# Two-layer sequence trunk: an mLSTM block followed by dilated local attention

A Trainium2 kernel in Tile, and a series of changes to it. Each change is traced through the code, then its result is given.

Four groups of 512 tokens pass through the mLSTM layer (`a_in`, `a_out`) and the projections of the second layer (`b_in`); after the last `a_out`, `pa.close()` frees pool `ap`, pool `bp` opens, and the last `b_in`, attention and the output follow. `project` loads each weight piece into `wraw`, splits it into high and low halves in `wh` and `wl`, and accumulates three matmuls per piece into each of four PSUM banks, which the Vector and Scalar engines evacuate while Pool takes products held in SBUF. `side` is a list of generators: each `pump()` advances `side[0]` by one step, so mLSTM and attention work is traced between the matmuls in a fixed code order. Tile derives all waits from that order and grants each tile a slot of its tag at its first write. The Trainium skill (SBUF — State Buffer) gives a partition 224 KiB, of which about 208 KiB are usable after the descriptor scratch.

## The inputs

The reference program's inputs, by name, type and shape:

~~~text
x: float32 [1, 2048, 1024]
p: float32 [2, 1, 2048, 256]
norm_a: float32 [1, 1024]
w_in_a: float32 [1, 1024, 4104]
conv_a: float32 [1, 4, 1024]
b_gate_a: float32 [1, 8]
hnorm_a: float32 [1, 1024]
w_out_a: float32 [1, 1024, 1024]
norm_kv: float32 [1024]
w_kv: float32 [1024, 1024]
knorm: float32 [128]
norm_b: float32 [1, 1024]
w_in_b: float32 [1, 1024, 2048]
qnorm_b: float32 [1, 128]
w_out_b: float32 [1, 512, 1024]
ple_norm: float32 [2, 1024]
w_ple_gate: float32 [2, 1024, 1024]
w_ple: float32 [2, 256, 1024]
~~~

## The kernel

This version passes the check below.

~~~python
from contextlib import ExitStack
import concourse.bass as bass
import concourse.tile as tile
from concourse import bass_utils, mybir
from concourse.masks import make_identity
from concourse._compat import with_exitstack
F32 = mybir.dt.float32
F32R = mybir.dt.float32r
BF16 = mybir.dt.bfloat16
AF = mybir.ActivationFunctionType
ALU = mybir.AluOpType
P = 128
SEQ = 2048
DM = 1024
T = 512
NT = T // P
NG = SEQ // T
KD = DM // P
NH = 4
DV = 256
EPS = 1e-6
ZN = 344
BIG = 1.0e30
PRE = 400
@with_exitstack
def trunk_kernel(ctx: ExitStack, tc: tile.TileContext, I: dict, O: dict, upto: int = 9):
    nc = tc.nc
    out = O["out"]
    const = ctx.enter_context(tc.tile_pool(name="const", bufs=1))
    dram = ctx.enter_context(tc.tile_pool(name="dram", bufs=1, space=bass.MemoryType.DRAM))
    psum = ctx.enter_context(tc.tile_pool(name="psum", bufs=8, space=bass.MemoryType.PSUM))
    wp = ctx.enter_context(tc.tile_pool(name="wp", bufs=1))
    xp = ctx.enter_context(tc.tile_pool(name="xp", bufs=12))
    tm = ctx.enter_context(tc.tile_pool(name="tm", bufs=2))
    sm = ctx.enter_context(tc.tile_pool(name="sm", bufs=2))
    def bank():
        return psum.tile([P, 512], F32, name="bank", tag="bank")
    ident = const.tile([P, P], F32, name="ident")
    make_identity(nc, ident)
    ones = const.tile([P, P], F32, name="ones")
    nc.vector.memset(ones, 1.0)
    mhalf = const.tile([P, 4], F32, name="mhalf")
    nc.vector.memset(mhalf, -0.5)
    gam = const.tile([P, 6, KD], F32, name="gam")
    nc.sync.dma_start(gam, I["gam"])
    G_A, G_H, G_KV, G_B, G_P = 0, 1, 2, 3, 4
    convw = const.tile([P, KD, 4], F32, name="convw")
    nc.sync.dma_start(convw, I["conv"])
    bgate = const.tile([P, 8], F32, name="bgate")
    nc.sync.dma_start(bgate, I["bgate"].broadcast_to([P, 8]))
    qkg = const.tile([P, 2, P], F32, name="qkg")
    nc.sync.dma_start(qkg, I["qkg"].broadcast_to([P, 2 * P]).rearrange("p (a d) -> p a d", a=2))
    masks = const.tile([P, 3, P], F32, name="masks")
    nc.sync.dma_start(masks, I["masks"])
    def scratch(name, shape):
        return O[name] if name in O else dram.tile(shape, F32, name=name)
    h2d = scratch("h2d", [NG, KD, P, T])
    kd = scratch("kd", [SEQ, 512])
    vd = scratch("vd", [SEQ, 512])
    qd = scratch("qd", [SEQ, 1536])
    zd = scratch("zd", [SEQ, 512])
    o1d = scratch("o1d", [SEQ, 520])
    o2d = scratch("o2d", [SEQ, 520])
    rowd = dram.tile([NG * NT, NH, 2, P], F32, name="rowd")
    def split(dst_h, dst_l, src, scale):
        nc.scalar.mul(dst_h, src, scale)
        if isinstance(scale, float) and scale == 1.0:
            nc.vector.tensor_tensor(dst_l, src, dst_h.bitcast(F32), op=ALU.subtract)
        else:
            nc.vector.scalar_tensor_tensor(
                dst_l, src, scale, dst_h.bitcast(F32), op0=ALU.mult, op1=ALU.subtract)
    def raw_piece(src, n):
        raw = wp.tile([P, n], F32, name="wraw", tag="wraw", bufs=5)
        nc.sync.dma_start(raw, src)
        return raw
    side = []
    def pump():
        while side:
            try:
                next(side[0])
                return
            except StopIteration:
                side.pop(0)
    def drain():
        while side:
            pump()
    def weights(src, n, scale):
        raw = raw_piece(src, n)
        wh = wp.tile([P, n], F32R, name="wh", tag="wh", bufs=5)
        wl = wp.tile([P, n], F32R, name="wl", tag="wl", bufs=5)
        split(wh, wl, raw, scale)
        return wh, wl
    def project(src, n, nk, X, feat, scale=None, hooks={}, order=None):
        acc = [bank() for _ in range(NT)]
        order = order or range(nk)
        for step, k in enumerate(order):
            xh, xl = X[k]
            sc = 1.0 if scale is None else scale if isinstance(scale, float) else scale[:, k:k + 1]
            with tc.high_priority(offset=PRE):
                wh, wl = weights(src[k], n, sc)
            for i in range(NT):
                cs = slice(i * P, (i + 1) * P)
                for j, (w, x) in enumerate(((wh, xh), (wl, xh), (wh, xl))):
                    first = step == 0 and j == 0
                    last = step == nk - 1 and j == 2
                    if feat:
                        nc.tensor.matmul(acc[i], w[:, cs], x, start=first, stop=last)
                    else:
                        nc.tensor.matmul(acc[i][:, :n], x[:, cs], w, start=first, stop=last)
            if step in hooks:
                hooks[step]()
            pump()
        return acc
    def new_x():
        return (xp.tile([P, T], F32R, name="xh", tag="xh"), xp.tile([P, T], F32R, name="xl", tag="xl"))
    def transposed(tiles, nk, scale, order=None):
        X = {}
        for k in order or range(nk):
            tp = bank()
            for t in range(NT):
                nc.tensor.transpose(tp[:, t * P:(t + 1) * P], tiles[t][:, k * P:(k + 1) * P], ident)
            X[k] = new_x()
            split(*X[k], tp, scale[:, k:k + 1] if scale is not None else 1.0)
        return X
    def rsqrt(dst, src, mul, n):
        t = sm.tile([P, 4], F32, name="rsq", tag="rsq", bufs=4)
        nc.vector.tensor_scalar(t[:, :n], src, mul, EPS, op0=ALU.mult, op1=ALU.add)
        nc.gpsimd.tensor_tensor(dst, t[:, :n], mhalf[:, :n], op=ALU.pow)
    def sumsq(dst, src):
        jk = sm.tile([P, 512], BF16, name="jk", tag="jk", bufs=1)
        n = src.shape[-1]
        nc.scalar.activation(jk[:, :n], src, AF.Square, accum_out=dst)
    def pj(n=512):
        return sm.tile([P, n], F32, name="pj", tag="pj", bufs=8)
    def squares(acc, k, src):
        if k == 0:
            nc.scalar.activation(acc, src, AF.Square)
        else:
            sq = sm.tile([P, T], F32, name="sq", tag="sq", bufs=2)
            nc.scalar.activation(sq, src, AF.Square)
            nc.gpsimd.tensor_tensor(acc, acc, sq, op=ALU.add)
    def new_acc():
        return sm.tile([P, T], F32, name="acc", tag="acc", bufs=2)
    def token_rstd(acc):
        ps = bank()
        for t in range(NT):
            nc.tensor.matmul(ps[:, t:t + 1], acc[:, t * P:(t + 1) * P], ones[:, 0:1], start=True, stop=True)
        r = sm.tile([P, NT], F32, name="rst", tag="rst", bufs=4)
        rsqrt(r, ps[:, 0:NT], 1.0 / DM, NT)
        return r
    def row_rstd(rst):
        ps = bank()
        for t in range(NT):
            dg = sm.tile([P, P], F32, name="dg", tag="dg", bufs=1)
            nc.vector.tensor_scalar_mul(dg, ident, rst[:, t:t + 1])
            nc.tensor.matmul(ps[:, t * P:(t + 1) * P], ones, dg, start=True, stop=True)
        rb = sm.tile([P, T], F32, name="rb", tag="rb", bufs=1)
        nc.scalar.copy(rb, ps)
        return rb
    def tok(g):
        return slice(g * T, (g + 1) * T)
    def mix_out(src, nk, X, res, l, order=None):
        h = tm.tile([P, KD, T], F32, name="h", tag="v", bufs=1)
        for k in range(KD):
            nc.sync.dma_start(h[:, k], res[k])
        sq = new_acc()
        X2 = []
        for grp in range(2):
            acc = project(src[grp], 512, nk, X, True, order=order)
            for i in range(NT):
                k = grp * NT + i
                nc.vector.tensor_tensor(h[:, k], acc[i], h[:, k], op=ALU.add)
                X2.append(new_x())
                split(*X2[k], h[:, k], gam[:, G_P + l, k:k + 1])
                squares(sq, k, h[:, k])
        return h, X2, sq
    def ple(l, g, h, X, sq, done):
        pT = []
        for k in range(2):
            with tc.high_priority(offset=PRE):
                praw = raw_piece(I["pT"][l, g, k], T)
                pT.append(new_x())
                split(*pT[k], praw, 1.0)
        st = {}
        hooks = {4: lambda: st.update(r=token_rstd(sq)), 6: lambda: st.update(rb=row_rstd(st["r"]))}
        for grp in range(2):
            acc = project(I["w_pg"][l, grp], 512, 8, X, True, hooks=hooks if grp == 0 else {})
            rb = st["rb"]
            ths = []
            for i in range(NT):
                th = pj()
                nc.vector.tensor_tensor(th, acc[i], rb, op=ALU.mult)
                nc.scalar.activation(th, th, AF.Tanh, scale=0.5)
                ths.append(th)
            acc = project(I["w_p"][l, grp], 512, 2, pT, True, 0.5)
            for i in range(NT):
                k = grp * NT + i
                nc.vector.scalar_tensor_tensor(ths[i], ths[i], 1.0, acc[i], op0=ALU.add, op1=ALU.mult)
                nc.vector.tensor_tensor(h[:, k], h[:, k], ths[i], op=ALU.add)
                done(k, h[:, k])
    pa = ExitStack()
    ap = pa.enter_context(tc.tile_pool(name="ap", bufs=1))
    tail = ap.tile([P, KD, 3], F32, name="tail")
    nc.vector.memset(tail, 0.0)
    cstate = ap.tile([P, NH, DV + 1], F32, name="cstate")
    nc.vector.memset(cstate, 0.0)
    mcar = ap.tile([NH, 1], F32, name="mcar")
    nc.vector.memset(mcar, 0.0)
    CQK = 0.25 * P ** -0.5
    def a_in(g):
        X = []
        sq = new_acc()
        for k in range(KD):
            with tc.high_priority(offset=PRE):
                raw = raw_piece(I["xT"][g, k], T)
                X.append(new_x())
                split(*X[k], raw, gam[:, G_A, k:k + 1])
                squares(sq, k, raw)
        st = {}
        hooks = {1: lambda: st.update(r=token_rstd(sq)), 4: lambda: st.update(rb=row_rstd(st["r"]))}
        qk = ap.tile([P, 2 * NH, T], F32, name="qk", tag="qk", bufs=1)
        for s, seg in enumerate(("q", "k")):
            acc = project(I["w_" + seg], 512, 8, X, True, hooks=hooks if s == 0 else {})
            rst, rb = st["r"], st["rb"]
            for i in range(NH):
                ct = s * NH + i
                u = pj(T + 3)
                nc.vector.tensor_copy(u[:, 0:3], tail[:, ct])
                nc.vector.tensor_tensor(u[:, 3:], acc[i], rb, op=ALU.mult)
                nc.vector.tensor_copy(tail[:, ct], u[:, T:])
                cv = pj()
                nc.vector.tensor_scalar_mul(cv, u[:, 0:T], convw[:, ct, 0:1])
                for j in range(1, 4):
                    nc.vector.scalar_tensor_tensor(
                        cv, u[:, j:j + T], convw[:, ct, j:j + 1], cv, op0=ALU.mult, op1=ALU.add)
                nc.scalar.activation(u[:, 0:T], cv, AF.Tanh, scale=0.5)
                nc.vector.scalar_tensor_tensor(qk[:, ct], u[:, 0:T], 1.0, cv, op0=ALU.add, op1=ALU.mult)
        half = sm.tile([P, NT], F32, name="halfa", tag="halfa", bufs=2)
        nc.vector.tensor_scalar_mul(half, rst, 0.5)
        z = ap.tile([P, NT, DM], F32, name="z", tag="z", bufs=1)
        ga = sm.tile([P, NT, 8], F32, name="ga", tag="ga", bufs=2)
        def zproj(grp):
            acc = project(I["w_z"][grp], ZN, 8, X, False)
            w = ZN if grp < 2 else ZN - 8
            c0 = grp * ZN
            for t in range(NT):
                nc.scalar.activation(z[:, t, c0:c0 + w], acc[t][:, :w], AF.Tanh, scale=half[:, t:t + 1])
                nc.vector.scalar_tensor_tensor(
                    z[:, t, c0:c0 + w], z[:, t, c0:c0 + w], 1.0, acc[t][:, :w], op0=ALU.add, op1=ALU.mult)
                if grp == 2:
                    nc.vector.scalar_tensor_tensor(
                        ga[:, t], acc[t][:, w:ZN], rst[:, t:t + 1], bgate, op0=ALU.mult, op1=ALU.add)
        zproj(2)
        log_forget(ga)
        pre = []
        side.extend(mlstm_pre(pre, qk, t, g * NT + t, ga[:, t]) for t in range(NT))
        v = tm.tile([P, NT, NH, DV + 1], F32, name="v", tag="v", bufs=1)
        nc.vector.memset(v[:, :, :, DV:], 1.0)
        for grp in range(2):
            acc = project(I["w_v"][grp], 512, 8, X, False)
            for t in range(NT):
                nc.scalar.mul(v[:, t, 2 * grp:2 * grp + 2, 0:DV],
                              acc[t].rearrange("p (h d) -> p h d", h=2), rst[:, t:t + 1])
        o = ap.tile([P, NT, DM], F32, name="o", tag="qk", bufs=1)
        def seq(hp):
            side.extend(mlstm(pre[t], v[:, t], o[:, t], rst[:, t:t + 1], hp) for t in range(NT))
        for grp in range(2):
            if grp == 1:
                drain()
                seq(0)
            acc = project(I["w_o"][grp], 512, 8, X, False)
            cs = slice(grp * 512, grp * 512 + 512)
            for t in range(NT):
                nc.scalar.activation(o[:, t, cs], acc[t], AF.Tanh, scale=half[:, t:t + 1])
                nc.gpsimd.tensor_scalar_add(o[:, t, cs], o[:, t, cs], 1.0)
        drain()
        seq(1)
        zproj(0)
        drain()
        def times(c0, c1):
            for t in range(NT):
                nc.vector.tensor_tensor(z[:, t, c0:c1], z[:, t, c0:c1], o[:, t, c0:c1], op=ALU.mult)
        times(0, ZN)
        times(2 * ZN, DM)
        zproj(1)
        times(ZN, 2 * ZN)
        return z
    def log_forget(ga):
        f = ga[:, :, 4:8]
        def st(name):
            return sm.tile([P, NT, NH], F32, name=name, tag=name, bufs=1)
        e, s, s2, pl = st("ge"), st("gs"), st("gs2"), st("gp")
        nc.vector.scalar_tensor_tensor(e, f, -1.0, f, op0=ALU.mult, op1=ALU.max)
        nc.scalar.activation(e, e, AF.Exp, scale=-1.0)
        nc.vector.tensor_scalar_add(s, e, 2.0)
        nc.vector.reciprocal(s, s)
        nc.vector.tensor_tensor(s, s, e, op=ALU.mult)
        nc.vector.tensor_tensor(s2, s, s, op=ALU.mult)
        nc.vector.tensor_scalar_mul(pl, s2, 1.0 / 17.0)
        for n in (15, 13, 11, 9, 7, 5, 3):
            nc.vector.scalar_tensor_tensor(pl, pl, 1.0 / n, s2, op0=ALU.add, op1=ALU.mult)
        nc.vector.scalar_tensor_tensor(pl, pl, 1.0, s, op0=ALU.add, op1=ALU.mult)
        nc.vector.tensor_scalar_min(f, f, 0.0)
        nc.vector.scalar_tensor_tensor(f, pl, -2.0, f, op0=ALU.mult, op1=ALU.add)
    def ml():
        return ap.tile([P, NH, P], F32, name="ml", tag="ml", bufs=13)
    def mlstm_pre(pre, qk, t, n, ga):
        ts_ = slice(t * P, (t + 1) * P)
        pg = bank()
        nc.tensor.transpose(pg[0:NH, 0:P], ga[:, 0:4], ident)
        nc.tensor.transpose(pg[0:NH, P:2 * P], ga[:, 4:8], ident)
        def rt(name):
            return ap.tile([NH, P], F32, name=name, tag=name, bufs=1)
        b, a, wr, gr = rt("rb_"), rt("ra_"), rt("rw_"), rt("rg_")
        rows = ap.tile([NH, 2, P], F32, name="rows", tag="rows", bufs=1)
        A, IR = rows[:, 0], rows[:, 1]
        nc.vector.tensor_tensor_scan(b, ones[0:NH], pg[0:NH, P:2 * P], 0.0, op0=ALU.mult, op1=ALU.add)
        nc.vector.tensor_tensor(a, pg[0:NH, 0:P], b, op=ALU.subtract)
        nc.vector.tensor_tensor_scan(A, ones[0:NH], a, mcar, op0=ALU.mult, op1=ALU.max)
        nc.vector.tensor_scalar(IR, A, mcar, None, op0=ALU.subtract)
        nc.scalar.activation(IR, IR, AF.Exp, scale=-1.0)
        nc.sync.dma_start(rowd[n], rows)
        br = ap.tile([P, NH, 2, P], F32, name="br", tag="br", bufs=2)
        nc.sync.dma_start(br.rearrange("p h a s -> p (h a s)"),
                          rowd[n:n + 1].rearrange("n h a s -> n (h a s)").broadcast_to([P, NH * 2 * P]))
        nc.vector.tensor_scalar(wr, a, A[:, P - 1:P], None, op0=ALU.subtract)
        nc.scalar.activation(wr, wr, AF.Exp)
        nc.vector.tensor_tensor(gr, A, b, op=ALU.add)
        nc.vector.tensor_copy(mcar, gr[:, P - 1:P])
        nc.vector.tensor_scalar_max(gr, gr, -88.0)
        nc.scalar.activation(gr, gr, AF.Exp, scale=-1.0)
        yield
        yield
        cp = bank()
        for j, r in enumerate((a, wr, gr)):
            nc.tensor.transpose(cp[:, j * NH:(j + 1) * NH], r, ident[0:NH, 0:NH])
        cols = sm.tile([P, 3, NH], F32, name="cols", tag="cols", bufs=5)
        nc.vector.tensor_copy(cols, cp[:, :3 * NH].rearrange("p (n h) -> p n h", n=3))
        AB, IB = br[:, :, 0], br[:, :, 1]
        kp = bank()
        for h in range(NH):
            nc.tensor.transpose(kp[:, h * P:(h + 1) * P], qk[:, NH + h, ts_], ident)
        kt = ml()
        nc.vector.scalar_tensor_tensor(
            kt, kp.rearrange("p (h s) -> p h s", h=NH), CQK,
            cols[:, 1].unsqueeze(2).broadcast_to([P, NH, P]), op0=ALU.mult, op1=ALU.mult)
        yield
        ed = ml()
        for h in range(NH):
            nc.vector.scalar_tensor_tensor(
                ed[:, h], AB[:, h], cols[:, 0, h:h + 1], masks[:, 2], op0=ALU.subtract, op1=ALU.max)
        nc.scalar.activation(ed, ed, AF.Exp, scale=-1.0)
        qi = ml()
        nc.gpsimd.tensor_tensor(qi, qk[:, 0:NH, ts_], IB, op=ALU.mult)
        dec = sm.tile([P, NH], F32, name="dec", tag="dec", bufs=5)
        nc.gpsimd.tensor_copy(dec, IB[:, :, P - 1])
        sp = bank()
        for h in range(NH):
            nc.tensor.matmul(sp[:, h * P:(h + 1) * P], qk[:, NH + h, ts_], qk[:, h, ts_], start=True, stop=True)
        wt = ml()
        nc.vector.scalar_tensor_tensor(
            wt, sp.rearrange("p (h s) -> p h s", h=NH), CQK, ed, op0=ALU.mult, op1=ALU.mult)
        pre.append((wt, qi, kt, dec, cols))
        yield
    def mlstm(pre, v, o, rst, hp):
        wt, qi, kt, dec, cols = pre
        dn = sm.tile([P, NH], F32, name="dn", tag="dn", bufs=2)
        ss = sm.tile([P, 2], F32, name="ssm", tag="ssm", bufs=2)
        for h in (2 * hp, 2 * hp + 1):
            np_ = bank()
            nc.tensor.matmul(np_[:, :DV + 1], wt[:, h], v[:, h], start=True, stop=False)
            nc.tensor.matmul(np_[:, :DV + 1], qi[:, h], cstate[:, h], start=False, stop=True)
            up = bank()
            nc.tensor.matmul(up[:, :DV + 1], kt[:, h], v[:, h], start=True, stop=True)
            nc.vector.scalar_tensor_tensor(
                cstate[:, h], cstate[:, h], dec[:, h:h + 1], up[:, :DV + 1], op0=ALU.mult, op1=ALU.add)
            nc.scalar.activation(dn[:, h:h + 1], np_[:, DV:DV + 1], AF.Abs)
            nc.vector.tensor_tensor(dn[:, h:h + 1], dn[:, h:h + 1], cols[:, 2, h:h + 1], op=ALU.max)
            nc.vector.reciprocal(dn[:, h:h + 1], dn[:, h:h + 1])
            hc = slice(h * DV, (h + 1) * DV)
            nc.vector.scalar_tensor_tensor(
                o[:, hc], np_[:, 0:DV], dn[:, h:h + 1], o[:, hc], op0=ALU.mult, op1=ALU.mult)
            sumsq(ss[:, h - 2 * hp:h - 2 * hp + 1], o[:, hc])
            yield
        rr = sm.tile([P, 2], F32, name="rr", tag="rr", bufs=4)
        rsqrt(rr, ss, 0.25 / DV, 2)
        nc.vector.tensor_scalar(rr, rr, rst, 0.25, op0=ALU.mult, op1=ALU.mult)
        for h in (2 * hp, 2 * hp + 1):
            hc = slice(h * DV, (h + 1) * DV)
            nc.vector.tensor_scalar(o[:, hc], o[:, hc], rr[:, h - 2 * hp:h - 2 * hp + 1], None, op0=ALU.mult)
    def a_out(g, y):
        order = (0, 1, 6, 7, 2, 3, 4, 5)
        X = transposed([y[:, t] for t in range(NT)], KD, gam[:, G_H], order)
        h, X, sq = mix_out(I["w_out_a"], 8, X, I["xT"][g], 0, order)
        sq2 = new_acc()
        X2 = []
        def done(k, hk):
            X2.append(new_x())
            split(*X2[k], hk, 1.0)
            squares(sq2, k, hk)
            nc.sync.dma_start(h2d[g, k], hk)
        ple(0, g, h, X, sq, done)
        return X2, sq2
    def rope_table(g, t, which):
        n = g * NT + t
        cst = sm.tile([P, P], F32, name="cst", tag="cst", bufs=2)
        nc.sync.dma_start(cst, I["cs"][n * P:(n + 1) * P, :])
        tab = sm.tile([P, 2, 2, 64], F32, name="tab", tag=f"tab{which}", bufs=(2, NT)[which])
        q = qkg[:, which].rearrange("p (a d) -> p a d", a=2)
        c, s = cst[:, 0:64], cst[:, 64:128]
        for a in range(2):
            nc.gpsimd.tensor_tensor(tab[:, 0, a], q[:, a], c, op=ALU.mult)
            nc.gpsimd.tensor_tensor(tab[:, 1, a], q[:, 1 - a], s, op=ALU.mult)
        nc.gpsimd.tensor_scalar_mul(tab[:, 1, 0], tab[:, 1, 0], -1.0)
        return tab
    def b_in(g, X, sq, late=lambda: None):
        def rows(t):
            return slice(g * T + t * P, g * T + (t + 1) * P)
        def normrope(acc, t, which, scale, dst, tab):
            ss = sm.tile([P, NH], F32, name="ssb", tag="ssb", bufs=2)
            for hh in range(NH):
                sumsq(ss[:, hh:hh + 1], acc[:, hh * P:(hh + 1) * P])
            rq = sm.tile([P, NH], F32, name="rq", tag="rq", bufs=2)
            nc.vector.tensor_scalar_mul(ss, ss, r2[:, t:t + 1])
            rsqrt(rq, ss, 1.0 / P, NH)
            nc.vector.tensor_scalar(rq, rq, rst[:, t:t + 1], scale, op0=ALU.mult, op1=ALU.mult)
            qn = pj()
            for hh in range(NH):
                nc.scalar.mul(qn[:, hh * P:(hh + 1) * P], acc[:, hh * P:(hh + 1) * P], rq[:, hh:hh + 1])
            q4 = qn.rearrange("p (h a d) -> p h a d", h=NH, a=2)
            ob, tt = pj(), pj()
            t4 = tt.rearrange("p (h a d) -> p h a d", h=NH, a=2)
            for a in range(2):
                nc.vector.tensor_tensor(
                    t4[:, :, a], q4[:, :, 1 - a], tab[:, 1:2, a].broadcast_to([P, NH, 64]), op=ALU.mult)
            nc.vector.tensor_tensor(
                ob.rearrange("p (h c) -> p h c", h=NH), qn.rearrange("p (h c) -> p h c", h=NH),
                tab[:, 0:1].rearrange("p b a d -> p b (a d)").broadcast_to([P, NH, P]), op=ALU.mult)
            nc.gpsimd.tensor_tensor(ob, ob, tt, op=ALU.add)
            nc.sync.dma_start(dst, ob)
        st = {}
        acc = project(I["w_kv"][0], 512, 8, X, False, gam[:, G_KV], hooks={5: lambda: st.update(r=token_rstd(sq))})
        rst = st["r"]
        half = sm.tile([P, NT], F32, name="halfb", tag="halfb", bufs=2)
        nc.vector.tensor_scalar_mul(half, rst, 0.5)
        r2 = sm.tile([P, NT], F32, name="r2", tag="r2", bufs=2)
        nc.vector.tensor_tensor(r2, rst, rst, op=ALU.mult)
        for t in range(NT):
            normrope(acc[t], t, 0, 1.0, kd[rows(t), :], rope_table(g, t, 0))
        acc = project(I["w_kv"][1], 512, 8, X, False, gam[:, G_KV])
        for t in range(NT):
            b = pj()
            nc.scalar.mul(b, acc[t], rst[:, t:t + 1])
            nc.sync.dma_start(vd[rows(t), :], b)
        tabs = [rope_table(g, t, 1) for t in range(NT)]
        def queries(grp):
            acc = project(I["w_in_b"][grp], 512, 8, X, False, gam[:, G_B])
            for t in range(NT):
                normrope(acc[t], t, 1, P ** -0.5, qd[rows(t), grp * 512:(grp + 1) * 512], tabs[t])
        queries(2)
        late()
        queries(1)
        queries(0)
        acc = project(I["w_in_b"][3], 512, 8, X, False, gam[:, G_B])
        for t in range(NT):
            zr, th = pj(), pj()
            nc.scalar.mul(zr, acc[t], half[:, t:t + 1])
            nc.scalar.activation(th, acc[t], AF.Tanh, scale=half[:, t:t + 1])
            nc.vector.scalar_tensor_tensor(th, th, 1.0, zr, op0=ALU.add, op1=ALU.mult)
            nc.sync.dma_start(zd[rows(t), :], th)
    for g in range(NG - 1):
        b_in(g, *a_out(g, a_in(g)))
    X, sq = a_out(NG - 1, a_in(NG - 1))
    pa.close()
    bp = ctx.enter_context(tc.tile_pool(name="bp", bufs=2))
    def strided(d, r, res, b, c0=0, c1=512):
        return d[b * P * r:(b + 1) * P * r, c0:c1].rearrange("(i r) c -> r i c", r=r)[res]
    def load(d, r, res, b, name, bufs, c0=0):
        t = bp.tile([P, 512], F32, name=name, tag=name, bufs=bufs)
        nc.sync.dma_start(t, strided(d, r, res, b, c0, c0 + 512))
        return t
    def turned(src, name, bufs, copy):
        tp = bank()
        for h in range(NH):
            nc.tensor.transpose(tp[:, h * P:(h + 1) * P], src[:, h * P:(h + 1) * P], ident)
        t = bp.tile([P, 512], F32, name=name, tag=name, bufs=bufs)
        copy(t, tp)
        return t
    def attend(grp, r, res, b, kv, prev, finish):
        kr = load(kd, r, res, b, "kr", 2)
        qr = load(qd, r, res, b, "qr", 2, grp * 512)
        if prev == "load":
            kp = load(kd, r, res, b - 1, "kr", 2)
        yield
        kv["k"] = turned(kr, "kT", 4, nc.scalar.copy)
        qT = turned(qr, "qT", 2, nc.vector.tensor_copy)
        if prev == "load":
            prev = {"k": turned(kp, "kT", 4, nc.scalar.copy), "v": load(vd, r, res, b - 1, "vt", 5)}
        kv["v"] = load(vd, r, res, b, "vt", 5)
        yield
        kvs = ([prev] if prev else []) + [kv]
        nk = len(kvs)
        n = nk * P
        mk = masks[:, 2 - nk:2].rearrange("p a k -> p (a k)")
        md = bp.tile([P, 8], F32, name="md", tag="md", bufs=4)
        nm = bp.tile([P, NH], F32, name="nm", tag="nm", bufs=2)
        prs = []
        for hp in range(2):
            h0 = 2 * hp
            sp = bank()
            for hh in range(2):
                hs = slice((h0 + hh) * P, (h0 + hh + 1) * P)
                for j in range(nk):
                    nc.tensor.matmul(sp[:, hh * n + j * P:hh * n + (j + 1) * P], qT[:, hs], kvs[j]["k"][:, hs],
                                     start=True, stop=True)
            pr = bp.tile([P, 2, 2 * P], F32, name="pr", tag="pr", bufs=4)
            prs.append(pr)
            for hh in range(2):
                h = h0 + hh
                nc.vector.tensor_tensor_reduce(
                    out=pr[:, hh, :n], in0=sp[:, hh * n:(hh + 1) * n], in1=mk,
                    scale=1.0, scalar=-3.0e38, op0=ALU.add, op1=ALU.max, accum_out=md[:, h:h + 1])
            nc.vector.tensor_scalar_mul(nm[:, h0:h0 + 2], md[:, h0:h0 + 2], -1.0)
            for hh in range(2):
                h = h0 + hh
                nc.scalar.activation(pr[:, hh, :n], pr[:, hh, :n], AF.Exp, bias=nm[:, h:h + 1],
                                     accum_out=md[:, 4 + h:5 + h])
        yield
        pTs = []
        for hp in range(2):
            tp = bank()
            for hh in range(2):
                for j in range(nk):
                    nc.tensor.transpose(tp[:, hh * n + j * P:hh * n + (j + 1) * P],
                                        prs[hp][:, hh, j * P:(j + 1) * P], ident)
            pT = bp.tile([P, 512], F32, name="pT", tag="pT", bufs=4)
            pTs.append(pT)
            (nc.scalar.copy if hp else nc.vector.tensor_copy)(pT[:, :2 * n], tp[:, :2 * n])
        yield
        op = bank()
        for h in range(NH):
            hs = slice(h * P, (h + 1) * P)
            c0 = (h % 2) * n
            for j in range(nk):
                nc.tensor.matmul(op[:, hs], pTs[h // 2][:, c0 + j * P:c0 + (j + 1) * P], kvs[j]["v"][:, hs],
                                 start=j == 0, stop=j == nk - 1)
        finish(op, md)
        yield
    def spill(od, r, res, b):
        def go(op, md):
            ot = bp.tile([P, 520], F32, name="ot", tag="ot", bufs=2)
            nc.scalar.copy(ot[:, 0:512], op)
            nc.vector.tensor_copy(ot[:, 512:], md)
            nc.sync.dma_start(strided(od, r, res, b, 0, 520), ot)
        return go
    def combine(n, y):
        rows = slice(n * P, (n + 1) * P)
        def go(op, md):
            oo = bp.tile([P, 2, 520], F32, name="oo", tag="oo", bufs=2)
            nc.sync.dma_start(oo[:, 0], o1d[rows, :])
            nc.sync.dma_start(oo[:, 1], o2d[rows, :])
            zt = bp.tile([P, 512], F32, name="zt", tag="zt", bufs=1)
            nc.sync.dma_start(zt, zd[rows, :])
            mm = bp.tile([P, NH], F32, name="mm", tag="mm", bufs=2)
            nc.vector.tensor_tensor(mm, oo[:, 0, 512:516], oo[:, 1, 512:516], op=ALU.max)
            nc.vector.tensor_tensor(mm, mm, md[:, 0:4], op=ALU.max)
            ee = bp.tile([P, 3, NH], F32, name="ee", tag="ee", bufs=2)
            nc.vector.tensor_tensor(ee[:, 0], md[:, 0:4], mm, op=ALU.subtract)
            nc.vector.tensor_tensor(
                ee[:, 1:3], oo[:, :, 512:516], mm.unsqueeze(1).broadcast_to([P, 2, NH]), op=ALU.subtract)
            nc.scalar.activation(ee, ee, AF.Exp)
            dd = bp.tile([P, 3, NH], F32, name="dd", tag="dd", bufs=2)
            nc.vector.tensor_tensor(dd[:, 0], ee[:, 0], md[:, 4:8], op=ALU.mult)
            nc.vector.tensor_tensor(dd[:, 1:3], ee[:, 1:3], oo[:, :, 516:520], op=ALU.mult)
            nc.vector.tensor_tensor(dd[:, 0], dd[:, 0], dd[:, 1], op=ALU.add)
            nc.vector.tensor_tensor(dd[:, 0], dd[:, 0], dd[:, 2], op=ALU.add)
            nc.vector.reciprocal(dd[:, 0], dd[:, 0])
            nc.vector.tensor_tensor(ee, ee, dd[:, 0:1].broadcast_to([P, 3, NH]), op=ALU.mult)
            for h in range(NH):
                hs = slice(h * P, (h + 1) * P)
                nc.scalar.mul(y[:, hs], op[:, hs], ee[:, 0, h:h + 1])
                for j in range(2):
                    nc.vector.scalar_tensor_tensor(
                        y[:, hs], oo[:, j, hs], ee[:, 1 + j, h:h + 1], y[:, hs], op0=ALU.mult, op1=ALU.add)
            nc.gpsimd.tensor_tensor(y, y, zt, op=ALU.mult)
        return go
    def staged(units):
        live = []
        units = list(units)
        while units or live:
            for u in list(live):
                try:
                    next(u)
                except StopIteration:
                    live.remove(u)
            if units:
                live.append(units.pop(0)())
                next(live[-1])
            yield
    def group1(blocks, kvs):
        return [lambda res=res, b=b: attend(
            1, 4, res, b, kvs.setdefault((res, b), {}),
            None if b == 0 else kvs.get((res, b - 1)) or "load", spill(o1d, 4, res, b))
            for res in range(4) for b in blocks]
    def group2():
        return [lambda res=res: attend(2, 16, res, 0, {}, None, spill(o2d, 16, res, 0)) for res in range(16)]
    near, ys = {}, {}
    def group0(g):
        ys[g] = [bp.tile([P, 512], F32, name="y", tag="y", bufs=6) for _ in range(NT)]
        return [lambda t=t, n=g * NT + t: attend(
            0, 1, 0, n, near.setdefault(n, {}), near.get(n - 1), combine(n, ys[g][t])) for t in range(NT)]
    side.append(staged(group1(range(3), {})))
    b_in(NG - 1, X, sq, lambda: side.append(staged(group2() + group0(0))))
    for g in range(NG):
        drain()
        X = transposed(ys[g], 4, None)
        if g + 1 < NG:
            side.append(staged((group1((3,), {}) if g == 0 else []) + group0(g + 1)))
        h, X, sq = mix_out(I["w_out_b"], 4, X, h2d[g], 1)
        ple(1, g, h, X, sq, lambda k, hk, g=g: nc.sync.dma_start(out[g, k], hk))
def layout(inputs):
    import numpy as np
    f = {k: np.asarray(v) for k, v in inputs.items()}
    d = {}
    x = f["x"].reshape(SEQ, DM)
    d["xT"] = np.ascontiguousarray(
        x.reshape(NG, T, KD, P).transpose(0, 2, 3, 1))
    p = f["p"].reshape(2, NG, T, 2, P)
    d["pT"] = np.ascontiguousarray(p.transpose(0, 1, 3, 4, 2))
    def pieces(w, n):
        k, c = w.shape
        return np.ascontiguousarray(w.reshape(k // P, P, c // n, n).transpose(2, 0, 1, 3))
    wa = f["w_in_a"][0]
    d["w_q"] = pieces(wa[:, 0:512], 512)[0]
    d["w_k"] = pieces(wa[:, 512:1024], 512)[0]
    d["w_v"] = pieces(wa[:, 1024:2048], 512)
    d["w_o"] = pieces(wa[:, 2048:3072], 512)
    d["w_z"] = pieces(wa[:, 3072:4104], ZN)
    d["w_out_a"] = pieces(f["w_out_a"][0], 512)
    d["w_pg"] = np.stack([pieces(f["w_ple_gate"][l], 512) for l in range(2)])
    d["w_p"] = np.stack([pieces(f["w_ple"][l], 512) for l in range(2)])
    d["w_kv"] = pieces(f["w_kv"], 512)
    d["w_in_b"] = pieces(f["w_in_b"][0], 512)
    d["w_out_b"] = pieces(f["w_out_b"][0], 512)
    g = np.stack([f["norm_a"][0], f["hnorm_a"][0], f["norm_kv"], f["norm_b"][0], f["ple_norm"][0], f["ple_norm"][1]])
    d["gam"] = np.ascontiguousarray(g.reshape(6, KD, P).transpose(2, 0, 1))
    d["conv"] = np.ascontiguousarray(f["conv_a"][0].reshape(4, KD, P).transpose(2, 1, 0))
    d["bgate"] = np.ascontiguousarray(f["b_gate_a"][0].reshape(1, 8))
    d["qkg"] = np.concatenate([f["knorm"], f["qnorm_b"][0]]).reshape(1, 2 * P)
    inv = (10000.0 ** (-np.arange(0, P, 2) / P)).astype(np.float32)
    ang = np.arange(SEQ, dtype=np.float32)[:, None] * inv[None, :]
    d["cs"] = np.concatenate([np.cos(ang), np.sin(ang)], axis=1)
    i, j = np.arange(P)[:, None], np.arange(P)[None, :]
    m = np.zeros((P, 3, P), np.float32)
    m[:, 0] = np.where(j >= i, 0.0, -BIG)
    m[:, 1] = np.where(j <= i, 0.0, -BIG)
    m[:, 2] = np.where(i <= j, 0.0, BIG)
    d["masks"] = m
    return d
def kernel(**inputs):
    import concourse.bacc as _bacc
    import concourse.tile as _tile
    from concourse import mybir as _mybir
    from concourse.bass_utils import run_bass_kernel_spmd as _run
    nc = _bacc.Bacc("TRN2", target_bir_lowering=False, num_devices=1)
    d = layout(inputs)
    arrays = {f"in_{k}": v for k, v in d.items()}
    args = {k: nc.dram_tensor(f"in_{k}", v.shape, _mybir.dt.from_np(v.dtype), kind="ExternalInput").ap()
            for k, v in d.items()}
    o = nc.dram_tensor("out_0", (NG, KD, P, T), _mybir.dt.float32, kind="ExternalOutput").ap()
    with _tile.TileContext(nc) as tc:
        trunk_kernel(tc, args, {"out": o})
    r = _run(nc, [arrays], core_ids=[0])
    return r.results[0]["out_0"].transpose(0, 3, 1, 2).reshape(1, SEQ, DM)
~~~

## The check

Each version is built for the chip and then run in the instruction-level simulator with its race detector on. The run must end, and the outputs must be finite and agree with the reference within bounds. A version can fail by a data race (a PSUM bank conflict among them), a semaphore race, a deadlock, NaN or inf, wrong values, a read of memory that it has not written, or a refusal by the build. The simulator fills memory that was never written with NaN and refuses most reads of bytes that still belong to an earlier tile. Tile gives a tile its slot at its first write; tiles of one tag take their slots in the order in which the code first writes them, while other ready work may be reordered; a deadlock over slots is found when the kernel is built.

## Change 1, to the kernel above

~~~diff
--- before.py
+++ after.py
@@ -43,15 +43,17 @@
     nc.vector.memset(mhalf, -0.5)
     gam = const.tile([P, 6, KD], F32, name="gam")
     nc.sync.dma_start(gam, I["gam"])
+    ready = {}
+    def constants():
+        nc.sync.dma_start(convw, I["conv"])
+        nc.sync.dma_start(bgate, I["bgate"].broadcast_to([P, 8]))
+        nc.sync.dma_start(qkg, I["qkg"].broadcast_to([P, 2 * P]).rearrange("p (a d) -> p a d", a=2))
+        nc.sync.dma_start(masks, I["masks"])
     G_A, G_H, G_KV, G_B, G_P = 0, 1, 2, 3, 4
     convw = const.tile([P, KD, 4], F32, name="convw")
-    nc.sync.dma_start(convw, I["conv"])
     bgate = const.tile([P, 8], F32, name="bgate")
-    nc.sync.dma_start(bgate, I["bgate"].broadcast_to([P, 8]))
     qkg = const.tile([P, 2, P], F32, name="qkg")
-    nc.sync.dma_start(qkg, I["qkg"].broadcast_to([P, 2 * P]).rearrange("p (a d) -> p a d", a=2))
     masks = const.tile([P, 3, P], F32, name="masks")
-    nc.sync.dma_start(masks, I["masks"])
     def scratch(name, shape):
         return O[name] if name in O else dram.tile(shape, F32, name=name)
     h2d = scratch("h2d", [NG, KD, P, T])
@@ -96,8 +98,11 @@
         for step, k in enumerate(order):
             xh, xl = X[k]
             sc = 1.0 if scale is None else scale if isinstance(scale, float) else scale[:, k:k + 1]
-            with tc.high_priority(offset=PRE):
-                wh, wl = weights(src[k], n, sc)
+            if k in ready:
+                wh, wl = ready.pop(k)
+            else:
+                with tc.high_priority(offset=PRE):
+                    wh, wl = weights(src[k], n, sc)
             for i in range(NT):
                 cs = slice(i * P, (i + 1) * P)
                 for j, (w, x) in enumerate(((wh, xh), (wl, xh), (wh, xl))):
@@ -215,7 +220,11 @@
                 raw = raw_piece(I["xT"][g, k], T)
                 X.append(new_x())
                 split(*X[k], raw, gam[:, G_A, k:k + 1])
+                if g == 0 and k < 4:
+                    ready[k] = weights(I["w_q"][k], 512, 1.0)
                 squares(sq, k, raw)
+        if g == 0:
+            constants()
         st = {}
         hooks = {1: lambda: st.update(r=token_rstd(sq)), 4: lambda: st.update(rb=row_rstd(st["r"]))}
         qk = ap.tile([P, 2 * NH, T], F32, name="qk", tag="qk", bufs=1)
@@ -229,8 +238,11 @@
                 nc.vector.tensor_tensor(u[:, 3:], acc[i], rb, op=ALU.mult)
                 nc.vector.tensor_copy(tail[:, ct], u[:, T:])
                 cv = pj()
-                nc.vector.tensor_scalar_mul(cv, u[:, 0:T], convw[:, ct, 0:1])
-                for j in range(1, 4):
+                c1 = pj()
+                nc.scalar.mul(cv, u[:, 0:T], convw[:, ct, 0:1])
+                nc.gpsimd.tensor_scalar_mul(c1, u[:, 1:1 + T], convw[:, ct, 1:2])
+                nc.gpsimd.tensor_tensor(cv, cv, c1, op=ALU.add)
+                for j in range(2, 4):
                     nc.vector.scalar_tensor_tensor(
                         cv, u[:, j:j + T], convw[:, ct, j:j + 1], cv, op0=ALU.mult, op1=ALU.add)
                 nc.scalar.activation(u[:, 0:T], cv, AF.Tanh, scale=0.5)
@@ -320,7 +332,7 @@
         nc.vector.tensor_scalar(IR, A, mcar, None, op0=ALU.subtract)
         nc.scalar.activation(IR, IR, AF.Exp, scale=-1.0)
         nc.sync.dma_start(rowd[n], rows)
-        br = ap.tile([P, NH, 2, P], F32, name="br", tag="br", bufs=2)
+        br = ap.tile([P, NH, 2, P], F32, name="br", tag="br", bufs=1)
         nc.sync.dma_start(br.rearrange("p h a s -> p (h a s)"),
                           rowd[n:n + 1].rearrange("n h a s -> n (h a s)").broadcast_to([P, NH * 2 * P]))
         nc.vector.tensor_scalar(wr, a, A[:, P - 1:P], None, op0=ALU.subtract)
@@ -405,7 +417,7 @@
         n = g * NT + t
         cst = sm.tile([P, P], F32, name="cst", tag="cst", bufs=2)
         nc.sync.dma_start(cst, I["cs"][n * P:(n + 1) * P, :])
-        tab = sm.tile([P, 2, 2, 64], F32, name="tab", tag=f"tab{which}", bufs=(2, NT)[which])
+        tab = sm.tile([P, 2, 2, 64], F32, name="tab", tag=f"tab{which}", bufs=NT)
         q = qkg[:, which].rearrange("p (a d) -> p a d", a=2)
         c, s = cst[:, 0:64], cst[:, 64:128]
         for a in range(2):
@@ -438,6 +450,7 @@
                 tab[:, 0:1].rearrange("p b a d -> p b (a d)").broadcast_to([P, NH, P]), op=ALU.mult)
             nc.gpsimd.tensor_tensor(ob, ob, tt, op=ALU.add)
             nc.sync.dma_start(dst, ob)
+        tabk = [rope_table(g, t, 0) for t in range(NT)]
         st = {}
         acc = project(I["w_kv"][0], 512, 8, X, False, gam[:, G_KV], hooks={5: lambda: st.update(r=token_rstd(sq))})
         rst = st["r"]
@@ -446,7 +459,7 @@
         r2 = sm.tile([P, NT], F32, name="r2", tag="r2", bufs=2)
         nc.vector.tensor_tensor(r2, rst, rst, op=ALU.mult)
         for t in range(NT):
-            normrope(acc[t], t, 0, 1.0, kd[rows(t), :], rope_table(g, t, 0))
+            normrope(acc[t], t, 0, 1.0, kd[rows(t), :], tabk[t])
         acc = project(I["w_kv"][1], 512, 8, X, False, gam[:, G_KV])
         for t in range(NT):
             b = pj()
@@ -548,7 +561,7 @@
         yield
     def spill(od, r, res, b):
         def go(op, md):
-            ot = bp.tile([P, 520], F32, name="ot", tag="ot", bufs=2)
+            ot = bp.tile([P, 520], F32, name="ot", tag="ot", bufs=1)
             nc.scalar.copy(ot[:, 0:512], op)
             nc.vector.tensor_copy(ot[:, 512:], md)
             nc.sync.dma_start(strided(od, r, res, b, 0, 520), ot)
@@ -583,6 +596,7 @@
                     nc.vector.scalar_tensor_tensor(
                         y[:, hs], oo[:, j, hs], ee[:, 1 + j, h:h + 1], y[:, hs], op0=ALU.mult, op1=ALU.add)
             nc.gpsimd.tensor_tensor(y, y, zt, op=ALU.mult)
+            done0.append(n)
         return go
     def staged(units):
         live = []
@@ -604,18 +618,19 @@
             for res in range(4) for b in blocks]
     def group2():
         return [lambda res=res: attend(2, 16, res, 0, {}, None, spill(o2d, 16, res, 0)) for res in range(16)]
-    near, ys = {}, {}
+    near, ys, done0 = {}, {}, []
     def group0(g):
         ys[g] = [bp.tile([P, 512], F32, name="y", tag="y", bufs=6) for _ in range(NT)]
         return [lambda t=t, n=g * NT + t: attend(
             0, 1, 0, n, near.setdefault(n, {}), near.get(n - 1), combine(n, ys[g][t])) for t in range(NT)]
     side.append(staged(group1(range(3), {})))
-    b_in(NG - 1, X, sq, lambda: side.append(staged(group2() + group0(0))))
+    b_in(NG - 1, X, sq, lambda: side.extend([iter(range(2)), staged(group2() + group0(0) + group1((3,), {}))]))
     for g in range(NG):
-        drain()
+        while len(done0) < (g + 1) * NT:
+            pump()
         X = transposed(ys[g], 4, None)
         if g + 1 < NG:
-            side.append(staged((group1((3,), {}) if g == 0 else []) + group0(g + 1)))
+            side.append(staged(group0(g + 1)))
         h, X, sq = mix_out(I["w_out_b"], 4, X, h2d[g], 1)
         ple(1, g, h, X, sq, lambda k, hk, g=g: nc.sync.dma_start(out[g, k], hk))
 def layout(inputs):
~~~

The change moves the first four `w_q` pieces, the constant loads and the `tab0` tables to new places, moves convolution work across engines, resizes `br`, `tab0` and `ot`, and replaces a `drain()` with a count in `done0`. Two things are to be checked: whether the weights held in `ready` leave enough `wh`/`wl` slots, and whether every `o1d` row is spilled before `combine` loads it.

`a_in(0)` runs `ready[k] = weights(I["w_q"][k], 512, 1.0)` for k = 0 to 3, which fills four of the five `wh` and `wl` slots. The next `project` is the one on `w_q`. Its steps 0 to 3 take `ready.pop(k)` and write no piece, and step 4 writes the fifth slot. Step 5 needs the slot of piece 0, whose twelve matmuls stand at step 0 and use no later piece; steps 6 and 7 follow likewise. Five slots suffice, and `ready` is then empty.

`combine(n)` loads `o1d` rows of block `n // 4`. Blocks 0 to 2 belong to the first `staged` entry, which ends within the 24 pumps before `late()`. Block 3 stands in the second entry; its first `qd` load falls in pump 23 after `late()`, while `queries(1)` ends at pump 8. `group0(1)` to `group0(3)` are appended behind that entry, and `pump()` exhausts `side[0]` first. Every spill therefore precedes its `combine`, and `o1d`, a `dram.tile`, carries the dependency. The delayed constant loads still stand in `a_in(0)` before the first read of `convw`, `bgate`, `qkg` or `masks`, and the 2 KiB added to `tab0` are less than the smaller `br` frees in `ap` (4 KiB) and the smaller `ot` in `bp` (2.03 KiB).

Verdict: it passes the check.

Result: the version passed the check.

## Change 2, on top of change 1

~~~diff
--- before.py
+++ after.py
@@ -332,7 +332,7 @@
         nc.vector.tensor_scalar(IR, A, mcar, None, op0=ALU.subtract)
         nc.scalar.activation(IR, IR, AF.Exp, scale=-1.0)
         nc.sync.dma_start(rowd[n], rows)
-        br = ap.tile([P, NH, 2, P], F32, name="br", tag="br", bufs=1)
+        br = ap.tile([P, NH, 2, P], F32, name="br", tag="br", bufs=2)
         nc.sync.dma_start(br.rearrange("p h a s -> p (h a s)"),
                           rowd[n:n + 1].rearrange("n h a s -> n (h a s)").broadcast_to([P, NH * 2 * P]))
         nc.vector.tensor_scalar(wr, a, A[:, P - 1:P], None, op0=ALU.subtract)
~~~

The change raises the `br` tag in `ap` from one slot to two and leaves everything else alone. Two things are to be checked: whether each `br` broadcast still reads `rowd[n]` only after `rows` has been stored there, and whether `ap` with the second `br` slot fits in SBUF beside `const`, `wp`, `xp`, `tm` and `sm`.

`nc.sync.dma_start(rowd[n], rows)` stores the rows, and the next `dma_start` broadcasts `rowd[n:n + 1]` into `br`. The Trainium skill (DMA: Bandwidth & Descriptors) states that a shared queue does not order a DMA behind the one whose bytes it reads; the completion semaphore does. `rowd` is a `dram.tile`, so its accesses are tracked and the load waits for the store. `n` is `g * NT + t`, so the 16 stores go to 16 different rows. This place holds.

Per partition, with tiles rounded up to 32 bytes, `const` takes 3.88 KiB, `wp` 30, `xp` 48, `tm` 16.06 and `sm` 38.53, of which `tab0` and `tab1` are 4 each: 136.47 KiB together.

In `ap`, `qk` and `z` take 16 KiB each, thirteen `ml` slots 26, `cstate`, `tail` and `mcar` 4.16, the four row tags 2, `rows` 1, and two `br` slots of 4 KiB make 8: 73.16 KiB. The sum is 209.63 KiB against 208, so pool `ap` cannot be placed.

Verdict: the build refuses it.

Result: the version was refused by the build.

~~~text
ValueError: Not enough space for pool "ap" with 73.15625 kb per partition, max_allocated=0 in MemoryType.SB. There was 71.375 kb per partition left
  Pool allocated at kernel.py:207
  line 687, in kernel: trunk_kernel(tc, args, {"out": o})
~~~

## Change 3, to the kernel above

~~~diff
--- before.py
+++ after.py
@@ -320,7 +320,7 @@
         nc.vector.tensor_scalar(IR, A, mcar, None, op0=ALU.subtract)
         nc.scalar.activation(IR, IR, AF.Exp, scale=-1.0)
         nc.sync.dma_start(rowd[n], rows)
-        br = ap.tile([P, NH, 2, P], F32, name="br", tag="br", bufs=2)
+        br = ap.tile([P, NH, 2, P], F32, name="br", tag="br", bufs=1)
         nc.sync.dma_start(br.rearrange("p h a s -> p (h a s)"),
                           rowd[n:n + 1].rearrange("n h a s -> n (h a s)").broadcast_to([P, NH * 2 * P]))
         nc.vector.tensor_scalar(wr, a, A[:, P - 1:P], None, op0=ALU.subtract)
@@ -405,7 +405,7 @@
         n = g * NT + t
         cst = sm.tile([P, P], F32, name="cst", tag="cst", bufs=2)
         nc.sync.dma_start(cst, I["cs"][n * P:(n + 1) * P, :])
-        tab = sm.tile([P, 2, 2, 64], F32, name="tab", tag=f"tab{which}", bufs=(2, NT)[which])
+        tab = sm.tile([P, 2, 2, 64], F32, name="tab", tag=f"tab{which}", bufs=NT)
         q = qkg[:, which].rearrange("p (a d) -> p a d", a=2)
         c, s = cst[:, 0:64], cst[:, 64:128]
         for a in range(2):
~~~

The change cuts the `br` tag from two slots to one and gives `tab0` four slots instead of two. Two things are to be checked: whether every read of one `br` tile in `mlstm_pre` precedes, in code order, the first write of the next, and whether the pools open together fit in SBUF, both while `ap` is open and while `bp` is.

The four `mlstm_pre` generators enter `side` in order, and `pump()` steps only `side[0]` until it raises `StopIteration`. Within one generator `br` is read through `AB` in the `ed` loop and through `IB` in `qi` and `dec`, all before the fourth `yield`. The next generator writes its `br` only after that. With one slot every read precedes the next first write, so no circle of waits arises.

For the space, tiles are rounded up to 32 bytes. `const` is 3.88 KiB, `wp` 30, `xp` 48, `tm` 16.06, and `sm` with four 1 KiB `tab0` slots 38.53: 136.47 KiB. `ap` with one 4 KiB `br` slot is 69.16, giving 205.63 KiB, which fits in 208.

After `pa.close()` those five pools stay open. `bp` holds `kr`, `qr` and `qT` at 12 KiB, `kT` 8, `vt` 10, `pr` 8, `pT` 8, `y` 12, `oo` 8.13, two `ot` slots 4.06, `zt` 2 and small tags 0.5: 72.69 KiB. The total is 209.16 KiB, above 208, and pool `bp` cannot be placed.

Verdict: the build refuses it.

Result: the version was refused by the build.

~~~text
ValueError: Not enough space for pool "bp" with 72.6875 kb per partition, max_allocated=0 in MemoryType.SB. There was 71.375 kb per partition left
  Pool allocated at kernel.py:475
  line 672, in kernel: trunk_kernel(tc, args, {"out": o})
~~~

## Change 4, on top of change 1

~~~diff
--- before.py
+++ after.py
@@ -265,6 +265,7 @@
         zproj(2)
         log_forget(ga)
         pre = []
+        side.append(iter(range(2)))
         side.extend(mlstm_pre(pre, qk, t, g * NT + t, ga[:, t]) for t in range(NT))
         v = tm.tile([P, NT, NH, DV + 1], F32, name="v", tag="v", bufs=1)
         nc.vector.memset(v[:, :, :, DV:], 1.0)
~~~

The change appends a two-step idle iterator to `side` ahead of the four `mlstm_pre` generators, so that their work starts two pumps later. Two things are to be checked: whether all reads of `qk` by `mlstm_pre` are issued before `o`, which shares the one-slot tag `qk`, is first written, and whether `pre` holds four entries when `mlstm(pre[t], ...)` is built in `seq`.

Each `mlstm_pre` has four yields, and `pump()` that meets `StopIteration` pops the entry and steps the next one in the same call. Pumps 1 and 2 are idle, so the generators occupy pumps 3–6, 7–10, 11–14 and 15–18. A `project` over eight pieces pumps eight times; two on `w_v` and the first on `w_o` give 24. The `kp` transposes, `qi` and the `sp` matmuls all stand before the fourth yield, so the last read of `qk` is issued at pump 18. The activation into `o[:, t, cs]` comes after pump 24. It waits in the one slot for readers that are all earlier in the code, and none of them reads `o`.

`pre.append((wt, qi, kt, dec, cols))` also precedes the fourth yield, so entries arrive at pumps 6, 10, 14 and 18. `seq(0)` runs when `grp == 1`, after `drain()` has emptied `side`, and `side.extend` evaluates `pre[0]` to `pre[3]` there. The twelve retained `ml` tiles and one `ed` fill exactly the 13 `ml` slots.

Verdict: it passes the check.

Result: the version passed the check.

## Change 5, on top of change 4

~~~diff
--- before.py
+++ after.py
@@ -333,7 +333,7 @@
         nc.vector.tensor_scalar(IR, A, mcar, None, op0=ALU.subtract)
         nc.scalar.activation(IR, IR, AF.Exp, scale=-1.0)
         nc.sync.dma_start(rowd[n], rows)
-        br = ap.tile([P, NH, 2, P], F32, name="br", tag="br", bufs=1)
+        br = ap.tile([P, NH, 2, P], F32, name="br", tag="br", bufs=2)
         nc.sync.dma_start(br.rearrange("p h a s -> p (h a s)"),
                           rowd[n:n + 1].rearrange("n h a s -> n (h a s)").broadcast_to([P, NH * 2 * P]))
         nc.vector.tensor_scalar(wr, a, A[:, P - 1:P], None, op0=ALU.subtract)
~~~

The change gives the `br` tag two slots instead of one, so that two broadcast tiles can be live in `mlstm_pre`. Two things are to be checked: whether the SBUF total, with `ap` open and `tab0` at four slots, stays within what a partition offers, and whether `qi` and `dec` still read the `IB` view of their own generator's `br` tile.

With tiles rounded up to 32 bytes, the pools open before `ap` take, per partition, 3.88 KiB for `const`, 30 for `wp` (three tags of five 2 KiB slots), 48 for `xp` (two tags of twelve), 16.06 for `tm` and 38.53 for `sm`, where `tab0` and `tab1` hold four 1 KiB slots each. That is 136.47 KiB.

`ap` adds 16 KiB for `qk` with `o`, 16 for `z`, 26 for thirteen `ml` slots, 4.16 for `cstate`, `tail` and `mcar`, 2 for the four row tags and 1 for `rows`. A `br` tile is 4 × 2 × 128 floats, 4 KiB, and two slots are 8. `ap` comes to 73.16 KiB, and 136.47 + 73.16 = 209.63 exceeds the usable 208.

`AB, IB = br[:, :, 0], br[:, :, 1]` are locals of one generator, and `qi` and `dec` read that `IB` before the generator ends, so each reads its own tile whatever the slot count. The data flow holds; pool `ap` does not fit, and the build stops there.

Verdict: the build refuses it.

Result: the version was refused by the build.

~~~text
ValueError: Not enough space for pool "ap" with 73.15625 kb per partition, max_allocated=0 in MemoryType.SB. There was 71.375 kb per partition left
  Pool allocated at kernel.py:207
  line 688, in kernel: trunk_kernel(tc, args, {"out": o})
~~~

## Change 6, on top of change 4

~~~diff
--- before.py
+++ after.py
@@ -562,7 +562,7 @@
         yield
     def spill(od, r, res, b):
         def go(op, md):
-            ot = bp.tile([P, 520], F32, name="ot", tag="ot", bufs=1)
+            ot = bp.tile([P, 520], F32, name="ot", tag="ot", bufs=2)
             nc.scalar.copy(ot[:, 0:512], op)
             nc.vector.tensor_copy(ot[:, 512:], md)
             nc.sync.dma_start(strided(od, r, res, b, 0, 520), ot)
~~~

The change gives the `ot` staging tile of `spill` two slots instead of one. Two things are to be checked: whether each `ot` slot is rewritten only after the store of its earlier tile to `o1d` or `o2d` has finished, and whether `bp` with the second slot fits in SBUF beside the pools that remain open after `pa.close()`.

`go` in `spill` writes `ot` with `nc.scalar.copy` and `nc.vector.tensor_copy`, and `nc.sync.dma_start(strided(od, r, res, b, 0, 520), ot)` reads it; 16 units store to `o1d` and 16 to `o2d`. A slot is released only after all accessors of its tile, the store included. With two slots the third tile's first copy waits for the first store. The Trainium skill (DMA: Bandwidth & Descriptors) states that the full 16 semaphore increments mean all data has landed, so no store reads rewritten bytes.

`pa.close()` removes `ap`, but `const` (3.88 KiB), `wp` (30), `xp` (48), `tm` (16.06) and `sm` (38.53) belong to `ctx` and stay: 136.47 KiB, which leaves 71.53 of 208.

`bp` needs 12 KiB for `kr`, `qr` and `qT`, 8 for `kT`, 10 for `vt`, 8 each for `pr` and `pT`, 12 for `y`, 8.13 for `oo`, 2 for `zt` and 0.5 for the small tags. Each `ot` slot is 2080 bytes, so two take 4.06. The sum, 72.69 KiB, is more than remains, and pool `bp` cannot be placed.

Verdict: the build refuses it.

Result: the version was refused by the build.

~~~text
ValueError: Not enough space for pool "bp" with 72.6875 kb per partition, max_allocated=0 in MemoryType.SB. There was 71.375 kb per partition left
  Pool allocated at kernel.py:489
  line 688, in kernel: trunk_kernel(tc, args, {"out": o})
~~~
